# A change to a kernel

A Trainium2 kernel in Tile. Each change is traced through the code before it is run; then its result is given, and at the end why.

## The inputs

From the reference program:

~~~python
D_MODEL = 1024
BATCH = 1
SEQ = 512
DEPTH = 1
GDN_HEADS = 8
GDN_DK = 128
GDN_DV = 128
GDN_CONV = 4
GDN_CHUNK = 64
DIL_PATTERN = ((128, 1), (512, 4), (2048, 16))
DIL_HEADS_PER_GROUP = 4
DIL_HD = 128
DIL_BLOCK = 128
N_EXPERTS = 64
TOP_K = 8
N_GROUPS = 8
TOPK_GROUPS = 4
D_EXPERT = 256
D_SHARED = 256
ROUTE_SCALE = 2.5
MOE_TOKEN_BLOCK = 512
EPS = 1e-6
GDN_QK_W = GDN_HEADS * GDN_DK
GDN_V_W = GDN_HEADS * GDN_DV
N_DIL_GROUPS = len(DIL_PATTERN)
DIL_HEADS = N_DIL_GROUPS * DIL_HEADS_PER_GROUP
DIL_W = DIL_HEADS * DIL_HD
DIL_OUT_W = DIL_HEADS_PER_GROUP * DIL_HD
SPLIT_WIDTHS = (GDN_QK_W, GDN_QK_W, GDN_V_W, GDN_V_W, GDN_HEADS, GDN_HEADS,
                DIL_W, DIL_W, DIL_W, D_MODEL, D_MODEL)
IN_W = sum(SPLIT_WIDTHS)
SPLIT_OFFSETS = tuple(sum(SPLIT_WIDTHS[:i + 1]) for i in range(len(SPLIT_WIDTHS) - 1))
kernel_name = "hybrid_gdn_dilated_moe_adaln"
_drawn_inputs = setup_inputs
def setup_inputs(seed: int = 0) -> dict:
    key = jax.random.key(seed)
    ks = jax.random.split(key, 24)
    L, D, E = DEPTH, D_MODEL, N_EXPERTS
    nrm = lambda k, shape, scale: jax.random.normal(k, shape, jnp.float32) * scale
    dt = jnp.exp(jax.random.uniform(ks[7], (L, GDN_HEADS), jnp.float32, math.log(1e-3), math.log(1e-1)))
    return {
        "x": nrm(ks[0], (BATCH, SEQ, D), 1.0),
        "c": nrm(ks[1], (BATCH, D), 1.0),
        "w_ada": nrm(ks[2], (L, D, 6 * D), 0.5 * D ** -0.5),
        "b_ada": nrm(ks[3], (L, 6 * D), 0.02),
        "g_mix": 1.0 + nrm(ks[4], (L, D), 0.05),
        "w_in": nrm(ks[5], (L, D, IN_W), D ** -0.5),
        "gdn_conv_w": nrm(ks[6], (L, GDN_CONV, 2 * GDN_QK_W + GDN_V_W), 0.5),
        "gdn_a_log": jnp.log(jax.random.uniform(ks[8], (L, GDN_HEADS), jnp.float32, 1.0, 16.0)),
        "gdn_dt_bias": dt + jnp.log(-jnp.expm1(-dt)),
        "gdn_norm_g": 1.0 + nrm(ks[9], (L, GDN_DV), 0.05),
        "dil_q_norm_g": 1.0 + nrm(ks[10], (L, DIL_HD), 0.05),
        "dil_k_norm_g": 1.0 + nrm(ks[11], (L, DIL_HD), 0.05),
        "w_up_gdn": nrm(ks[12], (L, GDN_V_W, D), GDN_V_W ** -0.5),
        "w_up_dil": nrm(ks[13], (L, DIL_OUT_W, D), DIL_OUT_W ** -0.5),
        "w_out": nrm(ks[14], (L, D, D), D ** -0.5),
        "g_ffn": 1.0 + nrm(ks[15], (L, D), 0.05),
        "w_router": nrm(ks[16], (L, D, E), D ** -0.5),
        "router_bias": nrm(ks[17], (L, E), 0.01),
        "w_exp_gate": nrm(ks[18], (L, E, D, D_EXPERT), D ** -0.5),
        "w_exp_up": nrm(ks[19], (L, E, D, D_EXPERT), D ** -0.5),
        "w_exp_down": nrm(ks[20], (L, E, D_EXPERT, D), D_EXPERT ** -0.5),
        "w_sh_gate": nrm(ks[21], (L, D, D_SHARED), D ** -0.5),
        "w_sh_up": nrm(ks[22], (L, D, D_SHARED), D ** -0.5),
        "w_sh_down": nrm(ks[23], (L, D_SHARED, D), D_SHARED ** -0.5),
    }
def setup_inputs(seed=0):
    import zlib
    import numpy as np
    out = dict(_drawn_inputs(seed))
    spreads = {}
    factors = {'gdn_norm_g': 3.615, 'dil_q_norm_g': 8.0, 'dil_k_norm_g': 7.662}
    for name, (base, spread) in spreads.items():
        noise = np.random.default_rng([zlib.crc32(name.encode()), seed]).standard_normal(out[name].shape)
        drawn = base * np.exp(spread * noise) if base else spread * noise
        out[name] = __import__('jax').numpy.asarray(drawn.astype(out[name].dtype))
    for name, factor in factors.items():
        out[name] = (out[name] * factor).astype(out[name].dtype)
    return out
~~~

## The kernel

This version passes the check below. Parts that the changes do not touch are left out, as marked.

~~~python
from contextlib import ExitStack
import concourse.bass as bass
import concourse.tile as tile
from concourse import mybir
from concourse._compat import with_exitstack
from concourse.masks import make_identity
F32 = mybir.dt.float32
F32R = mybir.dt.float32r
BF16 = mybir.dt.bfloat16
I32 = mybir.dt.int32
AF = mybir.ActivationFunctionType
ALU = mybir.AluOpType
AX = mybir.AxisListType
PSUM = bass.MemoryType.PSUM
DRAM = bass.MemoryType.DRAM
P = 128
# ... lines 17 to 22 stand in the diff
DK = 128
HALF = 2
E = 64
NS = 2
NPAIR = (E - NS) // 2
NO = 3
NQ = NPAIR + NS + NO
# ... lines 30 to 39 left out
class Fixed:
    def __init__(self, tiles):
        self.tiles = tiles
        self.turn = {tag: 0 for tag in tiles}
    def tile(self, shape, dt, name=None, tag=None, bufs=None):
        ts = self.tiles[tag]
        self.turn[tag] += 1
        return ts[(self.turn[tag] - 1) % len(ts)]
def take(pool, specs):
    tiles = {}
    for tag, (shape, dt, bufs) in specs.items():
        tiles[tag] = []
        for _ in range(bufs):
            t = pool.tile(shape, dt, name="fx", tag=tag, bufs=bufs)
            tiles[tag].append(t)
    return Fixed(tiles)
class Builder:
    def __init__(self, ctx, tc, A, out, dbg=None, stop=None):
# ... lines 58 to 60 left out
        self.ring = ctx.enter_context(tc.tile_pool(name="ring", bufs=2))
# ... lines 62 to 96 left out
        for last in self.chain:
# ... lines 98 to 122 left out
    def mm3(self, out, ls, rs, kd, part=None):
# ... lines 124 to 131 left out
    def transpose(self, out, in_):
        n = in_.shape[0]
        return self.nc.tensor.transpose(out=out, in_=in_, identity=self.ident[:n, :n]).ins
# ... lines 135 to 138 left out
    def constants(self):
# ... lines 140 to 148 left out
        nc.gpsimd.affine_select(self.incl, self.ones, pattern=[[1, P]], compare_op=ALU.is_ge, fill=0.0, base=0,
                                channel_multiplier=-1)
# ... lines 151 to 157 left out
        th = c.tile([P, KD], F32, name="cth")
        nc.scalar.activation(th, cc, AF.Tanh, scale=0.5)
        nc.vector.scalar_tensor_tensor(th, th, 1.0, cc, op0=ALU.add, op1=ALU.mult)
        self.cs = c.tile([P, KD], F32, name="cs")
# ... lines 162 to 164 left out
        ps = self.ps_tp()
# ... lines 166 to 174 left out
        ps = self.ps_tp()
# ... lines 176 to 200 left out
    def ada_columns(self, pool, idx, b, ps):
        nc = self.nc
        w = self.ada_load(idx * D + b * 256)
        cs = lambda k: self.cs[:, k : k + 1]
# ... lines 205 to 234 left out
    def input_stage(self, pool):
# ... lines 236 to 261 left out
        turn = [0]
# ... lines 263 to 276 left out
        def modulated(b):
# ... lines 278 to 282 left out
            for k in (2 * b, 2 * b + 1):
                xk = xnT[k // 4][:, k % 4, :]
# ... lines 285 to 322 left out
        self.pe, self.waiting, self.chain, self.free = [pe], [], iter(()), True
    def gate_weights(self, pool):
        nc, A = self.nc, self.A
        wr = pool.tile([P, KD, 16], F32, name="wba", tag="gb", bufs=2)
# ... lines 327 to 334 left out
        ps = self.early[2]
# ... lines 336 to 376 left out
    def gdn_sums(self, pool, t48, gf):
# ... lines 378 to 380 left out
        last = nc.tensor.matmul(pg[:, 32:64], self.ones, gf, start=True, stop=True)
# ... lines 382 to 393 left out
        def rows():
# ... lines 395 to 403 left out
    def conv_silu(self, pool, ps, col, out):
# ... lines 405 to 410 left out
        th = pool.tile([P, T], F32, name="cth2", tag="cth2", bufs=1)
        nc.scalar.activation(th, y, AF.Tanh)
        nc.vector.scalar_tensor_tensor(out, th, 1.0, y, op0=ALU.add, op1=ALU.mult)
# ... lines 414 to 523 left out
    def gdn_decay(self, h, gb, x, out):
        nc = self.nc
        ps = self.ps_tp()
        for c in range(NT):
            cs = slice(c * P, (c + 1) * P)
# ... lines 529 to 533 left out
    def gdn_solve(self, pool):
# ... lines 535 to 539 left out
        for j in range(31):
            n, w = 31 - j, j + 1
            pr = self.ring.tile([P, 256], F32, name="bp", tag="acc", bufs=2)
            pv = pr[:, : n * w].rearrange("s (i c) -> s i c", c=w)
# ... lines 544 to 563 left out
    def gdn_inverse(self, pool, dq0, pair):
# ... lines 565 to 576 left out
        def second(hh):
            us = slice(hh * NT, hh * NT + NT)
            p2, p3 = bank(), bank()
# ... lines 580 to 607 left out
    def gdn_recur(self, pool, pair):
# ... lines 609 to 614 left out
        for c in range(NT):
            cs = slice(c * P, (c + 1) * P)
            rho, qs, xs = [vn[:, hh * NT + c, :] for hh, _ in heads], {}, {}
# ... lines 618 to 628 left out
            for hh, h in heads:
                pb = self.ps_sm()
                last = mm(pb[:, 0:P], uu[:, hh * NT + c, :], rho[hh], start=True, stop=True)
                xs[hh] = pool.tile([P, P], F32, name="xs", tag="xs", bufs=2)
# ... lines 633 to 656 left out
        for hh, h in heads:
# ... lines 658 to 667 left out
            ov = vn[:, hh * NT : (hh + 1) * NT, :]
            nc.vector.tensor_tensor(ov, ov, m[:, :, None].to_broadcast([P, NT, P]), op=ALU.mult)
    def gdn_chain(self, pool, dq0, pair):
# ... lines 671 to 675 left out
        for last in self.gdn_recur(pool, pair):
# ... lines 677 to 681 left out
        for hh in range(HALF):
            ov = vn[:, hh * NT : (hh + 1) * NT, :]
            nc.vector.tensor_mul(ov, ov, self.zs[pair][:, :, hh * P : (hh + 1) * P])
    def gdn(self, dq0):
        nc, tc = self.nc, self.tc
        with tc.tile_pool(name="gdn", bufs=1, side="right", reuse_waits="tile") as pool:
# ... lines 688 to 740 left out
    def dil_project(self, pq, g, pr):
# ... lines 742 to 754 left out
        def turn(kind, dst, i2, qn):
# ... lines 756 to 759 left out
            if g:
                ov = dst.rearrange("p h (r l) -> p h r l", r=4)[:, :, :, i2 * 64 : i2 * 64 + 64]
                iv = pt.rearrange("p (h l r) -> p h r l", h=2, r=4)
            else:
                ov = dst[:, :, i2 * 256 : i2 * 256 + 256]
# ... lines 765 to 797 left out
    def dil_attend(self, pool, g, pr, qT, kT, vv):
# ... lines 799 to 801 left out
        parts = {}
        def scores(i2):
            sc = pool.tile([P, 512], F32, name="sc", tag="sc", bufs=2)
            ps = self.ps_sm()
            if g:
                xs = slice(i2 * 4, i2 * 4 + 4)
                s3 = sc.rearrange("p (x t) -> p x t", t=P)
                p3 = ps.rearrange("p (x t) -> p x t", t=P)
# ... lines 810 to 815 left out
            else:
                xs = slice(i2 * 2, i2 * 2 + 2)
                lo = P if i2 == 0 else 0
                s3 = sc.rearrange("p (x t) -> p x t", t=256)[:, :, lo:256]
                p3 = ps.rearrange("p (x t) -> p x t", t=256)[:, :, lo:256]
# ... lines 821 to 835 left out
        def turn(i2):
            xs, keys, sc = parts[i2]
# ... lines 838 to 846 left out
        def values(i2):
            xs, keys, pT = parts[i2]
            n = len(keys)
            po = self.ps_sm().rearrange("p (x t) -> p x t", t=P)
# ... lines 851 to 870 left out
        nc.gpsimd.affine_select(m0, z, pattern=[[1, 256]], compare_op=ALU.is_ge, fill=-BIG, base=0,
                                channel_multiplier=-1)
        nc.gpsimd.affine_select(m0, m0, pattern=[[-1, 256]], compare_op=ALU.is_ge, fill=-BIG, base=P,
                                channel_multiplier=1)
# ... lines 875 to 880 left out
        nc.gpsimd.iota(r4, pattern=[[0, 4], [1, 32]], base=0, channel_multiplier=0)
        nc.gpsimd.iota(rp, pattern=[[0, 4], [0, 32]], base=0, channel_multiplier=1)
# ... lines 883 to 924 left out
    def dil_mix(self, pool, pr):
        nc = self.nc
        st, so = [s[pr] for s in self.st], [s[pr] for s in self.so]
        og = [o[:, pr] for o in self.og]
        w1, w2 = self.dil_weights(pool, "s", [so[0], st[1], st[2]], (1, 2))
        for hf in range(2):
            xs = slice(4 * hf, 4 * hf + 4)
# ... lines 932 to 937 left out
        for hf in range(2):
            xs = slice(4 * hf, 4 * hf + 4)
# ... lines 940 to 943 left out
        for hh in range(2):
# ... lines 945 to 967 left out
    def dilated(self, ypool, dq0):
        nc, tc = self.nc, self.tc
        qkv = self.first
        with tc.tile_pool(name="dil", bufs=1, side="right", reuse_waits="tile") as pool:
# ... lines 972 to 990 left out
    def merge(self, pool):
# ... lines 992 to 999 left out
        for m2 in range(4):
            cs = slice(m2 * 256, m2 * 256 + 256)
            parts = [[None, None], [None, None]]
# ... lines 1003 to 1008 left out
                    t = pool.tile([P, T], F32, name="gt", tag="gt%d" % a, bufs=2)
# ... lines 1010 to 1028 left out
    def meta_constants(self, late):
        nc, c = self.nc, self.meta
        A = self.A
        wr = self.raw4()[:, 0 : KD * E].rearrange("p (k e) -> p k e", e=E)
        nc.sync.dma_start(wr, A["w_router"][0].rearrange("(p k) e -> p k e", k=KD))
        self.wr = late.tile([P, KD, 2, E], F32R, name="wr", tag="wr", bufs=1)
# ... lines 1035 to 1043 left out
        onesb = c.tile([P, P], BF16, name="onesb")
        nc.vector.memset(onesb, 1.0)
        self.onesb = onesb
# ... lines 1047 to 1049 left out
        nc.gpsimd.iota(io, pattern=[[1, P]], base=0, channel_multiplier=0)
# ... lines 1051 to 1054 left out
        self.rows = c.tile([P, NT], I32, name="rows")
        nc.gpsimd.iota(self.rows, pattern=[[P, NT]], base=0, channel_multiplier=1)
        self.ipf = c.tile([P, 1], F32, name="ipf")
# ... lines 1058 to 1070 left out
        self.pre = c.tile([P, NT + 1, E], BF16, name="pre")
        nc.gpsimd.memset(self.pre[:, 0, :], 0.0)
        self.pre2 = c.tile([P, NT + 1, 2, NPAIR], BF16, name="pre2")
        nc.gpsimd.memset(self.pre2[:, 0], 0.0)
        tb = self.opool.tile([P, 1024], F32, name="tb", tag="o4", bufs=4)
        self.comb = tb[:, 0:256].rearrange("p (i e) -> p i e", e=E)
        self.posm = tb[:, 256 : 256 + NT * NQ].rearrange("p (i q) -> p i q", q=NQ)
# ... lines 1078 to 1098 left out
    def route(self, a, b):
        nc, n = self.nc, b - a
        th = self.thr[:, a:b]
# ... lines 1102 to 1128 left out
        for i in range(a, b):
            nc.vector.tensor_tensor(self.pre[:, i + 1, :], self.pre[:, i, :], self.maskb[:, i, :], op=ALU.add)
        nc.vector.tensor_scalar(th, th, 1.0, 1e-30, op0=ALU.add, op1=ALU.max)
        for i in range(n):
            nc.vector.scalar_tensor_tensor(self.comb[:, a + i], th[:, i], 1.0, mask[:, i], op0=ALU.mult, op1=ALU.mult,
# ... lines 1134 to 1136 left out
        nc.vector.tensor_tensor(self.comb[:, a:b], self.comb[:, a:b], sm[:, :, 0:1].to_broadcast([P, n, E]),
# ... lines 1138 to 1145 left out
    def positions(self):
        nc = self.nc
        qs = slice(NPAIR, NPAIR + NS)
        self.split3([self.rv[:, :, qs, 3 + x] for x in range(3)], self.comb[:, :, 0:NS],
                    self.sp3[:, :, 0, 0:NS])
        ps = self.ps_tp()
        o = ps[:, 0 : NT * NS].rearrange("p (i q) -> p i q", q=NS)
        nc.tensor.matmul(o, self.strict, self.maskb[:, :, 0:NS], start=True, stop=False)
        nc.tensor.matmul(o, self.onesb, self.pre[:, 0:NT, 0:NS], start=False, stop=True)
        nc.vector.scalar_tensor_tensor(self.posm[:, :, qs], o, 1.0, self.maskb[:, :, 0:NS], op0=ALU.add,
                                       op1=ALU.mult)
    def pair_experts(self):
        nc, c = self.nc, self.meta
        pc = self.ps_tp()
        nc.tensor.matmul(pc[0:E, 0:1], self.pre[:, NT, :], self.onesb[:, 0:1], start=True, stop=True)
        nc.tensor.matmul(pc[0:E, 1 : 1 + E], self.onesb[:, 0:E], self.pre[:, NT, :], start=True, stop=True)
# ... lines 1162 to 1165 left out
        nc.vector.scalar_tensor_tensor(kr, kr, kc, self.ones[0:E, 0:E], op0=ALU.is_gt, op1=ALU.mult, accum_out=rank)
# ... lines 1167 to 1169 left out
        nc.tensor.matmul(pi[0:1, 0 : 2 * NQ], self.ipf[0:E], self.perm.rearrange("e s q -> e (s q)"),
# ... lines 1171 to 1173 left out
    def pair_weights(self):
        nc, c = self.nc, self.meta
        ct = self.dq0.tile([P, T], F32, name="ct", tag="qn", bufs=1)[0:E].rearrange("e (i t) -> e i t", t=P)
        pt = self.ps_tp()
        for i in range(NT):
            self.transpose(pt[0:E, i * P : (i + 1) * P], self.comb[:, i, :])
        nc.scalar.copy(ct, pt[0:E].rearrange("e (i t) -> e i t", t=P))
        n2 = 2 * NPAIR
        pw = self.ps_tp()
        for i in range(NT):
            nc.tensor.matmul(pw[:, i * n2 : (i + 1) * n2], ct[:, i, :], self.perm[:, :, 0:NPAIR], start=True, stop=True)
        w4 = pw[:, 0 : NT * n2].rearrange("p (i s q) -> p i s q", i=NT, s=2)
        nc.scalar.copy(self.wab, w4)
        mk = self.mk = c.tile([P, NT, 2, NPAIR], BF16, name="mk")
        nc.vector.tensor_single_scalar(mk, w4, 0.0, op=ALU.not_equal)
        nc.vector.tensor_tensor(mk[:, :, 0], mk[:, :, 0], mk[:, :, 1], op=ALU.is_gt)
    def pair_rows(self):
        nc, c, mk = self.nc, self.meta, self.mk
        n2 = 2 * NPAIR
        pre = self.pre2
        for i in range(NT):
            nc.vector.tensor_tensor(pre[:, i + 1], pre[:, i], mk[:, i], op=ALU.add)
        po = self.ps_tp()
        o = po[:, 0 : NT * n2]
        o4 = o.rearrange("p (i s q) -> p i s q", i=NT, s=2)
        flat = lambda x: x.rearrange("p i s q -> p (i s q)")
        nc.tensor.matmul(o, self.strict, flat(mk), start=True, stop=False)
        nc.tensor.matmul(o, self.onesb, flat(pre[:, 0:NT]), start=False, stop=True)
        cnt = po[:, NT * n2 : NT * n2 + n2]
        nc.tensor.matmul(cnt, self.onesb, pre[:, NT].rearrange("p s q -> p (s q)"), start=True, stop=True)
# ... lines 1204 to 1212 stand in the diff
            self.split3([rw[:, :, s, :, x] for x in range(3)], self.wab[:, :, s], u[:, :, s])
    def over_rows(self):
# ... lines 1215 to 1222 stand in the diff
            nc.vector.tensor_tensor(self.rv[:, :, qs, 3 + 3 * s : 6 + 3 * s], self.rv[:, :, s * NO : s * NO + NO, 3:6],
                                    ov[:, :, s, :, None].to_broadcast([P, NT, NO, 3]), op=ALU.mult)
        ps = self.ps_tp()
        flat = lambda x: x.rearrange("p i q -> p (i q)")
        nc.tensor.matmul(ps[:, 0 : NT * NO], self.strict, flat(mo), start=True, stop=False)
        for i in range(1, NT):
            nc.tensor.matmul(ps[:, i * NO : NT * NO], self.onesb, flat(mo[:, 0 : NT - i]), start=False,
                             stop=(i == NT - 1))
        o = ps[:, 0 : NT * NO].rearrange("p (i q) -> p i q", q=NO)
        nc.vector.scalar_tensor_tensor(self.posm[:, :, qs], o, 1.0, mo, op0=ALU.add, op1=ALU.mult)
    def split_flat(self, src, hi, lo):
        nc = self.nc
        for j in range(2):
            s = slice(j * 1024, j * 1024 + 1024)
            raw = self.raw4()
            nc.sync.dma_start(raw, src[:, s])
            nc.scalar.copy(hi[:, s], raw)
            nc.vector.tensor_sub(lo[:, s], raw, hi[:, s].bitcast(F32))
        return hi, lo
    def output_stage(self, late, ypool, dq0):
# ... lines 1243 to 1249 left out
        gt1 = t4("dq", "gt1")
        nc.sync.dma_start(gt1, self.modd[0].partition_broadcast(P))
        nc.vector.tensor_scalar_mul(gt1, gt1, 0.5)
# ... lines 1253 to 1260 left out
        wa = [self.split8(wo[:, :, b * 256 : b * 256 + 256], KD, 256) for b in range(2)]
        wb = [self.hpool.tile([P, KD, T], F32R, name="wob%d" % s, tag="t16", bufs=2) for s in range(2)]
        for b in range(2):
            cs = slice(b * 256, b * 256 + 256)
            for j in range(2):
                ks = slice(4 * j, 4 * j + 4)
                raw = self.raw4().rearrange("p (k n) -> p k n", n=256)
                nc.sync.dma_start(raw, wo[:, ks, 512 + b * 256 : 768 + b * 256])
                nc.scalar.copy(wb[0][:, ks, cs], raw)
                nc.vector.tensor_sub(wb[1][:, ks, cs], raw, wb[0][:, ks, cs].bitcast(F32))
        ss = [[self.meta.tile([P, 1], F32, name="ss%d%d" % (i, n), tag="ss%d%d" % (i, n), bufs=1) for n in range(2)]
              for i in range(NT)]
        def half(i, n):
            ls = lambda s, k: mT[s][k // 4][:, k % 4, i * P : (i + 1) * P]
            ps = self.ps_mm()
            if n == 0:
                for b in range(2):
                    self.mm3(ps[:, b * 256 : b * 256 + 256], ls, lambda s, k: wa[b][s][:, k, :], KD)
            else:
                self.mm3(ps, ls, lambda s, k: wb[s][:, k, :], KD)
            t = wt[:, (i + n) % 2]
            cs = slice(n * 512, n * 512 + 512)
            x2 = self.x2[:, i, cs]
            nc.vector.tensor_mul(t, ps, gt1[:, cs])
            nc.vector.tensor_add(x2, x2, t)
            junk = dq0.tile([P, T], BF16, name="j2", tag="qn", bufs=1)
            nc.scalar.activation(junk, x2, AF.Square, scale=float(D) ** -0.5, accum_out=ss[i][n])
            if n == 1:
                nc.scalar.dma_start(self.acc[i * P : (i + 1) * P, :], self.x2[:, i, :])
        xs = {}
        wt = self.opool.tile([P, 2, T], F32, name="wt", tag="o4", bufs=4)
# ... lines 1292 to 1303 left out
        def turn(i):
            hp = hps[i]
            if 1 <= i <= 2:
                x = late.tile([P, 2, 2, 4, P], F32R, name="xs", tag="mT0%d" % (i - 1), bufs=1)
                xh, xl = [[x[:, s, kk] for kk in range(2)] for s in range(2)]
            else:
                xh, xl = [[late.tile([P, 4, P], F32R, name="xs", tag="gt%d" % s, bufs=2) for _ in range(2)]
                          for s in range(2)]
            for kk in range(2):
                pt = self.ps_mm() if i % 2 else self.ps_tp()
                for j in range(4):
                    k = kk * 4 + j
                    self.transpose(pt[:, j * P : (j + 1) * P], hp[:, k * P : (k + 1) * P])
                p3 = pt.rearrange("p (k t) -> p k t", t=P)
                nc.scalar.copy(xh[kk], p3)
                nc.vector.tensor_sub(xl[kk], p3, xh[kk].bitcast(F32))
            xs[i] = lambda s, k: (xh, xl)[s][k // 4][:, k % 4, :]
        def router(i):
            lg = self.ps_sm()
            for k in range(KD):
                parts = [(lg[:, 0 : 2 * E], 0, self.wr[:, k]), (lg[:, 0:E], 1, self.wr[:, k, 0])]
                for m, (o, s, r) in enumerate(parts if k < KD - 1 else parts[::-1]):
                    nc.tensor.matmul(o, xs[i](s, k), r, start=(k + m == 0), stop=(k + m == KD))
# ... lines 1327 to 1329 left out
            self.hold = nc.scalar.activation(t, t, AF.Tanh, scale=0.5).ins
        ths = {}
        def shared_up(i):
            au = self.ps_sm()
            for a in range(2):
                self.mm3(au[:, a * 256 : a * 256 + 256], xs[i],
                         lambda s, k: sgu[a][s][:, k * 256 : k * 256 + 256], KD)
            ths[i] = self.gated(((self.meta, "sh_t", 2) if i < 2 else (self.ring, "acc", 2),), au, 1.0)
        def shared_down(i):
            hh = self.turned((None, (late, "sh_h", 1), (late, "sh_l", 1)), ths[i])
            y = dq0.tile([P, D], F32, name="ysh", tag="dv", bufs=1) if i % 2 else wt.rearrange("p n t -> p (n t)")
            for n in range(2):
# ... lines 1342 to 1344 left out
                cs = slice(n * 512, n * 512 + 512)
                nc.vector.tensor_mul(y[:, cs], ps, self.gt2[:, cs])
            self.scatter(self.rows[:, i : i + 1], y)
# ... lines 1348 to 1353 left out
        sgu = [self.split_flat(A[n][0].rearrange("(p k) f -> p (k f)", k=KD), *t)
# ... lines 1355 to 1358 left out
        turn(0)
        norm(1)
        half(3, 1)
        turn(1)
# ... lines 1363 to 1366 left out
        turn(2)
        router(1)
        turn(3)
# ... lines 1370 to 1375 left out
        self.expert_tiles(late, dq0)
        def slots():
            self.group_slots(0)
            shared_up(2)
            self.pair_experts()
            shared_up(3)
            self.pair_weights()
            shared_down(0)
# ... lines 1384 to 1393 stand in the diff
            shared_down(3)
# ... lines 1395 to 1400 stand in the diff
        th = p.tile([P, 256], F32, name="sw_t", tag=tag, bufs=bufs)
        self.gate_ins = [nc.scalar.activation(th, au[:, 0:256], AF.Silu).ins,
                         nc.vector.scalar_tensor_tensor(th, th, comb, au[:, 256:512], op0=ALU.mult, op1=ALU.mult).ins]
        return th
# ... lines 1405 to 1412 stand in the diff
            self.turn_ins = [nc.scalar.copy(hh, ps[:, 0:256].rearrange("p (j t) -> p j t", t=P)).ins]
            return hh
        p, tag, bufs = pools[1]
        hi = p.tile([P, 2, P], F32R, name="sw_h", tag=tag, bufs=bufs)
        p, tag, bufs = pools[2]
        lo = p.tile([P, 2, P], F32R, name="sw_l", tag=tag, bufs=bufs)
        p3 = ps[:, 0:256].rearrange("p (j t) -> p j t", t=P)
        self.turn_ins = [nc.scalar.copy(hi, p3).ins, nc.vector.tensor_sub(lo, p3, hi.bitcast(F32)).ins]
# ... lines 1421 to 1430 left out
    def make_jobs(self):
        self.jobs = [(NPAIR + e, [(e, 0)]) for e in range(NS)]
        self.pairs = []
        def weights(s, u):
            self.pairs.append(s * NQ + u)
            return NS + len(self.pairs) - 1
        q = 0
        for u in range(2 * NO, NPAIR):
            if u - 2 * NO in TRIPLES:
                v = q + NO
                b, a, c, d = weights(1, q), weights(0, q), weights(0, v), weights(1, v)
                self.jobs += [(q, [(b, 1), (a, 0)]), (NPAIR + NS + q, [(a, 0), (c, 1)]), (v, [(c, 0), (d, 1)])]
                q += 1
            self.jobs.append((u, [(weights(0, u), 0), (weights(1, u), 1)]))
    def group(self, k):
        if k < NS:
            return 0, 0, NS
        g = (k - NS) // 4
        return g + 1, NS + 4 * g, min(NS + 4 * g + 4, len(self.jobs))
    def tile_slot(self, k, eng, ps=None):
        nc = self.nc
        q = self.jobs[k][0]
        g, first, end = self.group(k)
# ... lines 1454 to 1460 left out
        sums = self.slot(place, lambda i: (self.posm[:, i, q : q + 1], self.rv[:, i, q, :]), eng, self.iota1)
        def rest():
            sums()
            if ps is None:
                nc.scalar.copy(m[:, x, :], bank[0])
            elif k + 1 == end:
                nc.scalar.copy(m.rearrange("p k x -> p (k x)"), ps[:, 0 : 9 * (end - first)])
# ... lines 1468 to 1471 left out
        ps = self.ps_tp()
# ... lines 1473 to 1477 left out
        nc.vector.scalar_tensor_tensor(m[:, :, 0], m[:, :, 2], self.npad, m[:, :, 0], op0=ALU.mult, op1=ALU.add)
        nc.vector.tensor_scalar(idx, m[:, :, 0], self.pad, None, op0=ALU.add)
        w = m[:, :, 3:9].rearrange("p k (s x) -> p k s x", x=3)
        nc.vector.tensor_tensor(cmb, w[:, :, :, 0], w[:, :, :, 1], op=ALU.add)
        nc.vector.tensor_tensor(cmb, cmb, w[:, :, :, 2], op=ALU.add)
# ... lines 1483 to 1494 stand in the diff
            nc.gpsimd.memset(x, 0.0)
            self.xg.append(x)
        self.wt, self.wd = [None] * 2, [None] * 4
        self.ys = []
    def weight_set(self, w):
        t = self.wt
        if t[w % 2] is None:
            wpool, tag = ((self.hpool, "t16"), (self.ypool, "y16"))[w % 2]
            t[w % 2] = [wpool.tile([P, 2, 2, 4, 256], F32R, name="w" + tag, tag=tag, bufs=2) for _ in range(2)]
        return t[w % 2]
    def down_tile(self, w):
        t = self.wd
        if t[w % 4] is None:
            tag = ("hi8", "lo8")[w % 2]
# ... lines 1509 to 1515 stand in the diff
        return self.raws[x]
    def gate_up_weights(self, w, load):
        nc = self.nc
        g = self.weight_set(w)
        for j in range(2):
            for a in range(2):
                raw = self.raw_tile()
                load(raw, a, j)
                def split(a=a, j=j, raw=raw):
                    rv = raw.rearrange("p (k f) -> p k f", f=256)
                    gh, gl = [g[j][:, s, a] for s in range(2)]
                    with ExitStack() as c:
                        for i in ([self.hold] if w == 1 and self.hold else self.turn_ins if w >= 3 else
                                  self.gate_ins if w == 2 and j == 1 else []):
                            c.enter_context(self.tc.issue_after(i))
                        nc.scalar.copy(gh, rv)
                    with self.tc.issue_after(self.gate_ins[1] if w == 2 else self.norm_ins) if w == 2 and j == 1 or (
# ... lines 1533 to 1538 left out
    def down_weights(self, w, load):
        d = self.down_tile(w)
        for j in range(2):
            load(d[:, j * 1024 : j * 1024 + 1024], 2, j)
    def gather(self, n, idx):
        xg = self.xg[n % 2]
        ap = bass.IndirectOffsetOnAxis(ap=idx, axis=0)
        self.gather_ins = self.nc.gpsimd.indirect_dma_start(out=xg, out_offset=None, in_=self.h2d, in_offset=ap,
                                                            bounds_check=T - 1, oob_is_err=False).ins
        return xg
    def scatter(self, idx, y):
        self.nc.gpsimd.indirect_dma_start(out=self.acc, out_offset=bass.IndirectOffsetOnAxis(ap=idx, axis=0), in_=y,
# ... lines 1551 to 1576 stand in the diff
        return au
    def down(self, ps, hh, w, first, last):
        nc = self.nc
        d = self.down_tile(w)
        for k in range(2):
# ... lines 1582 to 1588 stand in the diff
        slots, rows, x, out = {}, {}, {}, {}
        sw = ((self.ring, "acc", 2), (self.fx, "sw_f", 2))
        def begin(n):
            if n < len(tiles):
                slots[n] = prepare(n)
                rows[n] = self.gather(n, slots[n][0])
                ahead(n)
        def weights(kind, w):
            if w in final:
                kind(w, lambda raw, a, j: load(w, raw, a, j))
        def finish(e, hh):
            n, a, w, _ = flat[e]
            if a == 0:
                out[n] = [self.ps_mm(), self.ps_mm()]
            last = a == len(tiles[n]) - 1
            self.down(out[n], hh, w, a == 0, last)
            if last:
                y = self.ytile()
                for h in range(2):
                    cs = slice(h * 512, h * 512 + 512)
                    nc.vector.tensor_mul(y[:, cs], out[n][h], self.gt2[:, cs])
                del out[n]
                self.scatter(slots[n][0], y)
# ... lines 1612 to 1614 left out
        if between[0]:
            between[0]()
        begin(0)
        begin(1)
        if between[1]:
            between[1]()
        x[0] = self.tile_rows(rows.pop(0))
        weights(self.gate_up_weights, 1)
        self.hold = None
        weights(self.down_weights, 0)
        th = None
        for e, (n, a, w, s) in enumerate(flat):
            if a == 0 and e:
                begin(n + 2)
            if a == len(tiles[n]) - 1 and n + 1 < len(tiles):
                x[n + 1] = self.tile_rows(rows.pop(n + 1))
            hh = []
            def mid():
                if e:
                    hh.append(self.turned(sw, th))
# ... lines 1635 to 1642 stand in the diff
                weights(self.gate_up_weights, w + 2)
            if e == 0:
                weights(self.down_weights, 1)
                if between[2]:
                    between[2]()
                begin(2)
            if e:
                finish(e - 1, hh[0])
            if e == 1 and between[3]:
                between[3]()
        finish(len(flat) - 1, self.turned(sw, th))
# ... lines 1654 to 1662 left out
    def experts(self, between):
# ... lines 1664 to 1666 left out
        def prepare(n):
# ... lines 1668 to 1670 left out
        def load(w, raw, a, j):
            if w < NS:
                with self.behind():
                    self.load_ins = nc.sync.dma_start(raw, self.wexp[a][w][:, j * 1024 : j * 1024 + 1024]).ins
            else:
                u = self.pairs[w - NS]
                self.dyn_load(w, self.wi[:, u : u + 1], raw, a, j)
        def ahead(n):
            if n >= 2 and n + 4 < len(self.jobs):
                with self.tc.issue_after(self.gather_ins):
# ... lines 1681 to 1687 stand in the diff
        if (a, j) == (0, 0):
            with self.behind():
                self.xreg[w % 2] = nc.values_load(number, engines=(mybir.EngineType.SP,), min_val=0, max_val=E - 1)
        src = self.wexp[a][bass.ds(self.xreg[w % 2], 1), :, j * 1024 : j * 1024 + 1024]
        with self.behind():
            self.load_ins = nc.sync.dma_start(raw, src.rearrange("o p f -> p (o f)")).ins
    def behind(self):
# ... lines 1695 to 1709 stand in the diff
        ids = c.tile([NQ, 2], F32, name="o_ids")
        nc.vector.tensor_scalar(ids[:, 0:1], self.ipf[0:NQ], -float(NPAIR), 0.0, op0=ALU.add, op1=ALU.max)
        nc.vector.scalar_tensor_tensor(ids[:, 0:1], self.ipf[0:NQ], NPAIR + NS - 0.5, ids[:, 0:1], op0=ALU.is_lt,
                                       op1=ALU.mult)
        nc.vector.memset(ids[:, 1:2], 0.0)
# ... lines 1715 to 1726 stand in the diff
        cum = c.tile([NQ, 1], F32, name="o_cum")
        nc.vector.tensor_copy(cum, pc[0:NQ, 0:1])
        tot = c.tile([P, 1], I32, name="o_tot")
        nc.vector.tensor_copy(tot, pc[:, 1:2])
        un = c.tile([P, NJ], F32, name="o_un")
        nc.vector.tensor_copy(un, self.iota[:, 0:NJ])
        self.blocks = []
        for b in (4, 3, 2, 1, 0):
# ... lines 1735 to 1740 left out
            ws = slice(w0, w0 + (1 << b))
            nc.vector.tensor_scalar(un[:, ws], un[:, ws], hf, -float(w0), op0=ALU.add, op1=ALU.add)
        r = c.tile([NQ, 2 * NJ], F32, name="o_r")
        nc.vector.tensor_scalar(r[:, 0:NJ], un[0:NQ, :], cum, None, op0=ALU.is_ge)
        nc.vector.tensor_scalar_mul(r[:, NJ : 2 * NJ], r[:, 0:NJ], ext)
# ... lines 1746 to 1751 left out
        nc.vector.tensor_scalar(bu, bu, 1.0, float(P), op0=ALU.add, op1=ALU.mult)
        oh = c.tile([NQ, NJ], F32, name="o_ohj")
        nc.vector.tensor_scalar(oh, eu[0:NQ], self.ipf[0:NQ], None, op0=ALU.is_equal)
# ... lines 1755 to 1763 left out
    def extra_slot(self, u):
# ... lines 1765 to 1767 left out
        pos = c.tile([P, NT], F32, name="o_pos", tag="o_pos", bufs=2)
        sel = self.raw_tile()
        s3 = sel[:, 0 : NT * NQ].rearrange("p (i q) -> p i q", q=NQ)
        nc.vector.tensor_tensor(s3, self.posm, oh[:, None, :].to_broadcast([P, NT, NQ]), op=ALU.mult)
        nc.vector.tensor_reduce(pos, s3, axis=AX.X, op=ALU.add)
        nc.vector.tensor_scalar(pos, pos, self.bu[:, u : u + 1], None, op0=ALU.subtract)
        rv = c.tile([P, NT, 9], BF16, name="o_rv", tag="o_rv", bufs=2)
        rw = c.tile([P, NT, 9], F32, name="o_rw", tag="o_rw", bufs=2)
        for i in range(NT):
            s2 = sel[:, 256 : 256 + 9 * NQ].rearrange("p (x q) -> p x q", q=NQ)
            nc.vector.tensor_tensor(s2, self.rv[:, i].rearrange("p q x -> p x q"),
                                    oh[:, None, :].to_broadcast([P, 9, NQ]), op=ALU.mult)
# ... lines 1780 to 1784 left out
        ps = self.ps_tp()[:, 0:9]
        self.slot(lambda: ps, lambda i: (pos[:, i : i + 1], rv[:, i, :]), nc.gpsimd, self.iota1)()
        nc.scalar.copy(m[:, 0, :], ps)
        self.slot_out(m, idx, cmb)
        return idx, cmb[:, 0]
    def overflow(self):
        nc, tc = self.nc, self.tc
        ps = [P, 512]
# ... lines 1793 to 1798 left out
        def block(b, w0):
            n = nc.values_load(self.bits[:, b : b + 1], min_val=0, max_val=16)
            with tc.If(n > 0):
                self.run([[(2 * x, 0), (2 * x + 1, 1)] for x in range(1 << b)], lambda x: self.extra_slot(w0 + x),
# ... lines 1803 to 1808 left out
def hybrid_kernel(ctx, tc, A, out, dbg=None, stop=None):
# ... lines 1810 to 1821 left out
    b.meta = ctx.enter_context(tc.tile_pool(name="meta", bufs=1, reuse_waits="tile"))
    late = ctx.enter_context(tc.tile_pool(name="late", bufs=1, side="right", reuse_waits="tile"))
# ... lines 1824 to 1844 left out
~~~

## The check

Each version is built for the chip and then run in the instruction-level simulator with its race detector on. The run must end, and the outputs must be finite and agree with the reference within bounds. A version can fail by a data race, a semaphore race, a deadlock, NaN or inf, wrong values, a read of memory that it has not written, or a refusal by the build. The simulator fills memory that was never written with NaN and refuses most reads of bytes that still belong to an earlier tile. Tile gives a tile its slot at its first write; tiles of one tag take their slots in the order in which the code first writes them, while other ready work may be reordered; a deadlock over slots is found when the kernel is built. The race detector takes semaphore waits and drains, with what follows from them, as order. Queue order serves between TensorE's matmuls and transposes, except in the row-tile case below; on another engine it does not order a compute instruction's write after an earlier compute instruction's read, whatever the distance. It also counts as data races, when nothing orders them, two engines on one PSUM bank and 32-partition quadrant, reads included; two matmuls from different row tiles of one tiling mode into one bank and quadrant; and two Pool instructions in which different Q7 cores both read or both write the same 16 partitions, the cores being counted from each operand's start partition. A wait on an engine's compute instruction covers its earlier compute instructions. Most reads of SBUF or PSUM bytes last written under another tensor's name are refused, padding included.

## Change 1, to the kernel above

~~~diff
--- before.py
+++ after.py
@@ -17,6 +17,7 @@
 T = 512
 D = 1024
 KD = D // P
+M = 64
 NT = T // P
 EPS = 1e-6
 H = 8
@@ -1204,9 +1205,17 @@
         u = self.sp3
         nc.vector.scalar_tensor_tensor(u, o4, 1.0, mk, op0=ALU.add, op1=ALU.mult)
         pos = self.posm[:, :, 0:NPAIR]
-        cb = cnt[:, NPAIR:n2]
-        nc.vector.tensor_tensor(pos, mk[:, :, 0], cb[:, None, :].to_broadcast([P, NT, NPAIR]), op=ALU.mult)
+        cb = c.tile([P, 2, NPAIR], F32, name="cb")
+        nc.vector.tensor_scalar(cb[:, 0], cnt[:, NPAIR:n2], float(M), None, op0=ALU.min)
+        nc.vector.tensor_scalar(cb[:, 1], cnt[:, NPAIR:n2], -float(M), 0.0, op0=ALU.add, op1=ALU.max)
+        bc = lambda x: cb[:, x : x + 1].to_broadcast([P, NT, NPAIR])
+        nc.vector.tensor_tensor(pos, mk[:, :, 0], bc(0), op=ALU.mult)
         nc.vector.tensor_tensor(pos, pos, u[:, :, 0], op=ALU.add)
+        t = u[:, :, 0]
+        nc.vector.scalar_tensor_tensor(t, pos, P + 0.5, bc(1), op0=ALU.is_gt, op1=ALU.mult)
+        nc.vector.tensor_tensor(pos, pos, t, op=ALU.add)
+        nc.vector.tensor_scalar(t, u[:, :, 1], M + 0.5, float(P - M), op0=ALU.is_gt, op1=ALU.mult)
+        nc.vector.tensor_tensor(pos, pos, t, op=ALU.add)
         nc.vector.tensor_tensor(pos, pos, u[:, :, 1], op=ALU.add)
         rw = self.rv[:, :, 0:NPAIR, 3:9].rearrange("p i q (s x) -> p i s q x", x=3)
         for s in range(2):
@@ -1215,8 +1224,11 @@
         nc, c = self.nc, self.meta
         qs = slice(NPAIR + NS, NQ)
         ov = c.tile([P, NT, 2, NO], BF16, name="ov")
-        nc.vector.tensor_single_scalar(ov, self.posm[:, :, 0 : 2 * NO].rearrange("p i (s q) -> p i s q", s=2), P + 0.5,
-                                       op=ALU.is_gt)
+        po = self.posm[:, :, 0 : 2 * NO].rearrange("p i (s q) -> p i s q", s=2)
+        mb = self.mk[:, :, 1, 0 : 2 * NO].rearrange("p i (s q) -> p i s q", s=2)
+        nc.vector.tensor_single_scalar(ov, po, P + 0.5, op=ALU.is_gt)
+        nc.vector.tensor_tensor(ov, ov, mb, op=ALU.is_gt)
+        nc.vector.scalar_tensor_tensor(po, ov, 0.5, po, op0=ALU.is_lt, op1=ALU.mult)
         mo = self.mo = c.tile([P, NT, NO], BF16, name="mo")
         nc.vector.tensor_tensor(mo, ov[:, :, 0], ov[:, :, 1], op=ALU.max)
         for s in range(2):
@@ -1384,10 +1396,8 @@
             self.pair_rows()
             shared_down(1)
         def rest():
-            xl = late.tile([P, 4, 4, P], F32R, name="xl", tag="mT00", bufs=1)
-            self.fx.tiles["xl"] = [xl[:, x] for x in range(4)]
-            rx = late.tile([P, 2, 1024], F32, name="rx", tag="mT01", bufs=1)
-            self.raws[8:10] = [rx[:, x] for x in range(2)]
+            xx = [late.tile([P, 2, 4, 2, P], F32R, name="xx", tag="mT0%d" % x, bufs=1) for x in range(2)]
+            self.fx.tiles["xx"] = [xx[x // 2][:, x % 2] for x in range(4)]
         def pairs():
             shared_down(2)
             self.group_slots(NS)
@@ -1395,6 +1405,20 @@
         self.experts((slots, rest, pairs, self.over_rows))
     def swiglu(self, pools, au, comb):
         return self.turned(pools, self.gated(pools, au, comb))
+    def gated_second(self, pools, au, comb):
+        nc = self.nc
+        p, tag, bufs = pools[0]
+        th = p.tile([P, 256], F32, name="sw_t", tag=tag, bufs=bufs)[0:M]
+        part = self.fx.tile([P, T], F32, tag="part")[0:M]
+        both = self.fx.tile([P, T], F32, tag="sum")[0:M]
+        nc.scalar.copy(part, au[M : 2 * M])
+        for j in range(2):
+            cs = slice(j * 256, j * 256 + 256)
+            nc.vector.tensor_add(both[:, cs], au[0:M, cs], part[:, cs])
+        self.gate_ins = [nc.scalar.activation(th, both[:, 0:256], AF.Silu).ins,
+                         nc.vector.scalar_tensor_tensor(th, th, comb[0:M], both[:, 256:512], op0=ALU.mult,
+                                                        op1=ALU.mult).ins]
+        return th
     def gated(self, pools, au, comb):
         nc = self.nc
         p, tag, bufs = pools[0]
@@ -1405,8 +1429,14 @@
     def turned(self, pools, th):
         nc = self.nc
         ps = self.ps_sm()
+        rows = th.shape[0]
         for j in range(2):
-            self.transpose(ps[:, j * P : (j + 1) * P], th[:, j:256:2])
+            self.transpose(ps[:, j * P : j * P + rows], th[:, j:256:2])
+        if rows < P:
+            hh = self.fx.tile([P, 2, P], F32, tag="sw_s")
+            pv = ps[:, 0:256].rearrange("p (j t) -> p j t", t=P)[:, :, 0:rows]
+            self.turn_ins = [nc.scalar.copy(hh[:, :, 0:rows], pv).ins]
+            return hh
         if len(pools) == 2:
             p, tag, bufs = pools[1]
             hh = p.tile([P, 2, P], F32, name="sw_f", tag=tag, bufs=bufs)
@@ -1483,12 +1513,14 @@
     def expert_tiles(self, late, dq0):
         nc = self.nc
         rx = [late.tile([P, 2, 1024], F32, name="rx", tag="mT1%d" % x, bufs=1) for x in range(2)]
-        self.raws = [rx[x // 2][:, x % 2] for x in range(4)] + [None] * 6
+        self.raws = [rx[x // 2][:, x % 2] for x in range(4)] + [None] * 4
         self.turn = 0
-        sw = late.tile([P, 2, 2, P], F32, name="sw", tag="wr", bufs=1)
-        self.fx = Fixed({"xh": [late.tile([P, 4, P], F32R, name="xh", tag="gt%d" % (x // 2), bufs=2) for x in range(4)],
-                         "xl": [], "sw_f": [sw[:, x] for x in range(2)]})
-        self.fx.turn["xl"] = 0
+        sw = late.tile([P, 4, 2, P], F32, name="sw", tag="wr", bufs=1)
+        nc.gpsimd.memset(sw[:, 2:4], 0.0)
+        self.fx = Fixed({"part": [late.tile([P, T], F32, name="part", tag="gt0", bufs=2) for _ in range(2)],
+                         "sum": [late.tile([P, T], F32, name="sum", tag="gt1", bufs=2) for _ in range(2)],
+                         "sw_f": [sw[:, x] for x in range(2)], "sw_s": [sw[:, 2 + x] for x in range(2)]})
+        self.fx.turn["xx"] = 0
         self.xg = []
         for tag in ("dq", "dk"):
             x = dq0.tile([P, D], F32, name="xg", tag=tag, bufs=1)
@@ -1509,7 +1541,7 @@
             t[w % 4] = self.ring.tile([P, 2048], F32, name="wd", tag=tag, bufs=2)
         return t[w % 4]
     def raw_tile(self):
-        x = self.turn % 10
+        x = self.turn % 8
         self.turn += 1
         if self.raws[x] is None:
             self.raws[x] = self.raw4()
@@ -1551,26 +1583,32 @@
                                           in_offset=None, bounds_check=T - 1, oob_is_err=False, compute_op=ALU.add)
     def tile_rows(self, xg):
         nc = self.nc
-        xh, xl = [[self.fx.tile([P, 4, P], F32R, tag=tag) for _ in range(2)] for tag in ("xh", "xl")]
+        xx = [self.fx.tile([P, 4, 2, P], F32R, tag="xx") for _ in range(2)]
         for kk in range(2):
             pt = self.ps_tp()
             for j in range(4):
                 k = kk * 4 + j
                 self.transpose(pt[:, j * P : (j + 1) * P], xg[:, k * P : (k + 1) * P])
             p3 = pt.rearrange("p (k t) -> p k t", t=P)
-            nc.scalar.copy(xh[kk], p3)
-            nc.vector.tensor_sub(xl[kk], p3, xh[kk].bitcast(F32))
-        return xh, xl
-    def gate_up(self, x, w, mid):
+            nc.scalar.copy(xx[kk][:, :, 0], p3)
+            nc.vector.tensor_sub(xx[kk][:, :, 1], p3, xx[kk][:, :, 0].bitcast(F32))
+        return xx
+    def gate_up(self, x, w, mid, second=False):
         nc = self.nc
         g = self.weight_set(w)
         au = self.ps_sm()
         o = au.rearrange("p (a f) -> p a f", a=2)
         for k in range(KD):
-            if k == 5:
+            if k == (6 if second else 5):
                 mid()
-            l = [x[s][k // 4][:, k % 4, :] for s in range(2)]
             r = [g[k // 4][:, s, :, k % 4, :] for s in range(2)]
+            xk = x[k // 4][:, k % 4]
+            if second:
+                parts = [(o, xk[:, :, 0:M], r[0]), (o[0:M], xk[:, 0, 0:M], r[1])]
+                for m, (oo, l, rr) in enumerate(parts if k < KD - 1 else parts[::-1]):
+                    nc.tensor.matmul(oo, l, rr, start=(k + m == 0), stop=(k + m == KD))
+                continue
+            l = [xk[:, s] for s in range(2)]
             nc.tensor.matmul(o, l[0], r[0], start=(k == 0), stop=False)
             nc.tensor.matmul(o, l[0], r[1], start=False, stop=False)
             nc.tensor.matmul(o, l[1], r[0], start=False, stop=(k == KD - 1))
@@ -1582,7 +1620,7 @@
             for n in range(2):
                 c = k * D + n * 512
                 nc.tensor.matmul(ps[n], hh[:, k, :], d[:, c : c + 512], start=first and k == 0, stop=last and k == 1)
-    def run(self, tiles, prepare, load, ahead=lambda n: None, between=(None,) * 4):
+    def run(self, tiles, prepare, load, ahead=lambda n: None, between=(None,) * 4, seconds=()):
         nc = self.nc
         flat = [(n, a, w, s) for n, ws in enumerate(tiles) for a, (w, s) in enumerate(ws)]
         final = {w: e for e, (n, a, w, s) in enumerate(flat)}
@@ -1635,8 +1673,9 @@
                 for split in self.pending:
                     split()
                 self.pending = []
-            au = self.gate_up(x[n], w, mid)
-            th = self.gated(sw, au, slots[n][1][:, s : s + 1])
+            second = w in seconds
+            au = self.gate_up(x[n], w, mid, second)
+            th = (self.gated_second if second else self.gated)(sw, au, slots[n][1][:, s : s + 1])
             if e >= 2 and final[flat[e - 2][2]] == e - 2:
                 weights(self.down_weights, flat[e - 2][2] + 2)
             if final[w] == e:
@@ -1681,7 +1720,8 @@
                     later.append(self.tile_slot(n + 4, nc.vector))
             if n == 16:
                 self.extra_table()
-        self.run([ws for _, ws in self.jobs], prepare, load, ahead, between)
+        seconds = [NS + x for x, u in enumerate(self.pairs) if u >= NQ]
+        self.run([ws for _, ws in self.jobs], prepare, load, ahead, between, seconds)
         self.overflow()
     def dyn_load(self, w, number, raw, a, j):
         nc = self.nc
@@ -1695,15 +1735,18 @@
         return self.tc.issue_after(self.load_ins) if self.load_ins else ExitStack()
     def extra_table(self):
         nc, c = self.nc, self.meta
-        cu = c.tile([P, NQ], BF16, name="o_cu")
-        nc.vector.tensor_tensor(cu[:, 0:NPAIR], self.pre2[:, NT, 0], self.pre2[:, NT, 1], op=ALU.add)
-        nc.vector.tensor_copy(cu[:, NPAIR : NPAIR + NS], self.pre[:, NT, 0:NS])
-        co = cu[:, NPAIR + NS : NQ]
+        cu = c.tile([P, 2, NQ], BF16, name="o_cu")
+        nc.vector.tensor_tensor(cu[:, 0, 0:NPAIR], self.pre2[:, NT, 0], self.pre2[:, NT, 1], op=ALU.add)
+        nc.vector.tensor_copy(cu[:, 0, NPAIR : NPAIR + NS], self.pre[:, NT, 0:NS])
+        nc.vector.memset(cu[:, 1], 0.0)
+        nc.vector.tensor_copy(cu[:, 1, 0:NPAIR], self.pre2[:, NT, 1])
+        co = cu[:, 0, NPAIR + NS : NQ]
         nc.vector.tensor_tensor(co, self.mo[:, 0], self.mo[:, 1], op=ALU.add)
         for i in range(2, NT):
             nc.vector.tensor_tensor(co, co, self.mo[:, i], op=ALU.add)
         ps = self.ps_tp()
-        nc.tensor.matmul(ps[0:NQ, 0:1], cu, self.onesb[:, 0:1], start=True, stop=True)
+        for s in range(2):
+            nc.tensor.matmul(ps[0:NQ, 3 * s : 3 * s + 1], cu[:, s], self.onesb[:, 0:1], start=True, stop=True)
         for s in range(2):
             nc.tensor.matmul(ps[0:NQ, 1 + s : 2 + s], self.perm[:, s], self.ipf[0:E],
                              start=True, stop=True)
@@ -1715,12 +1758,16 @@
         nc.vector.tensor_add(ids, ids, ps[0:NQ, 1:3])
         ext = c.tile([NQ, 1], F32, name="o_ext")
         t = c.tile([NQ, 2], F32, name="o_t")
-        nc.vector.tensor_scalar(ext, ps[0:NQ, 0:1], P + 0.5, None, op0=ALU.is_gt)
-        nc.vector.tensor_scalar(t[:, 0:1], ps[0:NQ, 0:1], 2 * P + 0.5, None, op0=ALU.is_gt)
-        nc.vector.tensor_scalar(t[:, 1:2], ps[0:NQ, 0:1], 3 * P + 0.5, None, op0=ALU.is_gt)
+        last = c.tile([NQ, 1], F32, name="o_last")
+        nc.vector.scalar_tensor_tensor(last, self.ipf[0:NQ], 2 * NO - 0.5, ps[0:NQ, 0:1], op0=ALU.is_gt, op1=ALU.mult)
+        nc.vector.tensor_scalar_add(t[:, 0:1], ps[0:NQ, 3:4], float(P - M))
+        nc.vector.scalar_tensor_tensor(t[:, 0:1], ps[0:NQ, 3:4], M + 0.5, t[:, 0:1], op0=ALU.is_gt, op1=ALU.mult)
+        nc.vector.tensor_tensor(last, last, t[:, 0:1], op=ALU.max)
+        nc.vector.tensor_scalar(ext, last, P + 0.5, None, op0=ALU.is_gt)
+        nc.vector.tensor_scalar(t[:, 0:1], last, 2 * P + 0.5, None, op0=ALU.is_gt)
+        nc.vector.tensor_scalar(t[:, 1:2], last, 3 * P + 0.5, None, op0=ALU.is_gt)
         nc.vector.tensor_add(ext, ext, t[:, 0:1])
         nc.vector.tensor_add(ext, ext, t[:, 1:2])
-        nc.vector.scalar_tensor_tensor(ext, self.ipf[0:NQ], 2 * NO - 0.5, ext, op0=ALU.is_gt, op1=ALU.mult)
         pc = self.ps_tp()
         nc.tensor.matmul(pc[0:NQ, 0:1], self.incl[0:NQ, 0:NQ], ext, start=True, stop=True)
         nc.tensor.matmul(pc[:, 1:2], self.ones[0:NQ, :], ext, start=True, stop=True)
~~~

### Trace

1. The hunks in order.
 - `M = 64` is added.
 - `pair_rows`: new tile `cb` in `meta`; `posm[:, :, 0:NPAIR]` is rebuilt, with `u[:, :, 0]` reused as `t`.
 - `over_rows`: `ov` is masked by `mk`; `posm` of the first 6 pairs is partly zeroed.
 - `rest`: `xl`/`rx` become two `xx` tiles on `mT00`, `mT01`.
 - `gated_second` is new: `part`, `sum`, `au` halves.
 - `turned`: a 64-row path into `sw_s`.
 - `expert_tiles`: `raws` 10 to 8, `sw` doubled plus a Pool memset, `gt0`/`gt1` hold `part`/`sum`.
 - `tile_rows`/`gate_up`: hi and lo are interleaved, with a packed stationary operand.
 - `run`/`experts`: `seconds`.
 - `extra_table`: `cu` doubled, PSUM column 3 used, new tile `o_last`.

2. Positions. `cnt[:, NPAIR:n2]` is the count c1 of the s=1 experts. `cb[:, 0]` = min(c1, 64) and `cb[:, 1]` = max(c1-64, 0). With c1=70, c0=70, the s=1 tokens have u1 = 1..70; those above 64.5 gain 64, giving 1..64 and 129..134. The s=0 tokens get 64+u0 = 65..134; those above 128.5 gain 6, giving 65..128 and 135..140. No slot is used twice and none is skipped. With c1=10, s=0 starts at 11. A token in neither has u=0 and pos=0. A token in both has `mk[:, :, 0]` cleared by `is_gt`, so it sits among the s=1 rows. Thus the s=1 rows of the first tile fit in slots 1..64.

3. Is `u[:, :, 0]` still needed when `t` overwrites it? The add of `u[:, :, 0]` into `pos` precedes `t`, and `u[:, :, 1]` is not touched. The later `split3` gets `u[:, :, s]` as its last argument, as before, after every read of the counts. Closed. `cb` is written in both halves before `bc(0)` and `bc(1)`, with one PSUM input per instruction. It is 248 bytes.

4. `over_rows`. `ov` = pos > 128.5 and not `mk1`; then pos is multiplied by `ov < 0.5`. The s=0-only overflow tokens go to the NO jobs through `mo`, and their own position becomes 0, so the extras cannot take them again. The s=1 overflow of q<6 keeps 129.. for the extras. Could zeroing harm a slot match already issued or issued later? The match for a first tile covers 128 positions through `iota1`; a position above 128 and a position of 0 (used for absent tokens) both mean no row. `mk` was written in `pair_weights`, earlier in the code.

5. `extra_table`. `cu[:, 1]` is zeroed, then filled from `pre2[:, NT, 1]`, so PSUM column 3 is c1. For q>=6 `last` = max(c0+c1, c1+64 if c1>64.5). With 70/70 it is max(140, 134) = 140, the end found in step 2; with 10/70 it is 134, also right. For q<6 only the c1 term remains, matching step 4. The four PSUM columns 0, 3, 1, 2 are each single start/stop groups; `first_mm` clears bits and not data, as the Trainium skill's PSUM page states. `scalar_tensor_tensor` has one PSUM input in both uses. c1 above 448 would pass 512 and lose rows; against a mean load of 64 tokens per expert that is remote.

6. `seconds`. `pairs` holds s*NQ+u, so `u >= NQ` means s=1. In a triple, `b` and `d` are s=1; `a` and `c` are s=0. The overflow job `[(a, 0), (c, 1)]` contains neither `b` nor `d`, so its full 128 rows are computed. The extras' `run` passes no `seconds`, so s=1 overflow rows get all rows.

7. `gate_up` packed. `xk` is [P, 2, P]; `xk[:, :, 0:M]` gives 2 x 64 = 128 columns: hi rows to output partitions 0..63, lo rows to 64..127. The second matmul adds hi x wlo on 0..63. Flags: k=0, m=0 starts; k=1..6 neither; k=7 is reversed, so the 64-column one runs first and the full one at k+m=8 stops. The start covers all four quadrants, so the 64-row matmul accumulates. Both use K=128 from partition 0, hence one row tile. The sum hi·whi + lo·whi + hi·wlo equals the old three terms.

8. Is the stationary operand with two free dimensions legal? Its dims are steps 128 and 1 along one partition, within the 4-D layout the SBUF page describes, and dim 0 steps one row. Whether the builder insists on a flat stationary is not shown; the skill names no such limit. This stays the main residual risk.

9. `gated_second`. ACT copies `au[64:128]` to `part[0:64]`; both starts are quadrant-aligned. DVE then reads `au[0:64]` with `part[0:64]`: one PSUM and one SBUF input, both at partition 0. The add waits for `part`, and it uses quadrants 0-1 against ACT's 2-3. `both` is written in columns 0:256 and 256:512 before Silu and the multiply read them. `comb[0:M]` matches. Rows 0..63 beyond c1 carry an s=1 weight of 0.

10. `turned`. `th` has 64 rows, so `ident[:64, :64]` serves and the output is [128, 64] at columns 0 and 128. The copy writes `hh[:, :, 0:64]`; `down` reads `hh[:, k, :]` over 128 columns. Who writes 64..127? `nc.gpsimd.memset(sw[:, 2:4], 0.0)`, and no later line touches them, so rows 64..127 add zero to the accumulated output.

11. The slot of `sw`: 4x2x128x4 = 4096 bytes; `wr` is 8x2x64x4 = 4096. The memset waits for the router's reads of `wr`; no router call appears in the printed code from `expert_tiles` on, and the routing results are needed there. No cycle through the Pool queue follows.

12. Tags. `xx` is 2x4x2x128x4 = 8192 bytes, the size of the `turn(1)`/`turn(2)` tiles on `mT00`/`mT01`. `shared_up(2)` runs in `slots`, ahead of `rest`, and the first `tile_rows` follows `between[1]()`, so `fx.tiles["xx"]` exists by then. `part` and `sum` are 2048 bytes, as the `gt` tiles are; `turn(3)`'s readers finish in `shared_up(3)`. Two `xx` per call from four gives alternate tiles, so tile n and n+1 never share.

13. `raws` down to 8: can a load overwrite a raw not yet split? Sets 0 and 1 take 4 each; the `hold` test for w=1 only works if its split is traced before `self.hold = None`, and set 0's must precede the first matmul that reads it. Later a set takes 4, of which two are pending and are flushed by `mid` before the next set loads; an extra's `sel` takes a fifth. Five of 8 is within the rotation. Indices 4..7 come from `raw4()`, four tiles as before, once `rest` had filled 8 and 9.

14. `mid` at k=6 still precedes the load of w+2 and `finish(e - 1, hh[0])`. `sw_s` rotates over two tiles while each is consumed by the `finish` that follows its `turned`.

15. Weighing: no printed line yields a race, a bad read or a wrong count. The riskiest new access is `down` reading columns 64..127 of `sw_s`, closed by the memset; next is the two-dimensional stationary operand, which only a builder rule out of view could refuse. The forecast is a pass.

Verdict before the run: it passes the check (chance of passing: 77 in 100).

### Result

The version was refused by the build.

~~~text
AssertionError: matmul: the stationary operand (lhsT) lowers to [[2048, 128], [128, 2], [1, 64]], which must be a [K, M] pattern with exactly one free dimension (got 3 dims including the partition dim); slice or rearrange lhsT so its free dims merge (the compiler back end: "RHS AP can only have one free dimension")
  line 1405, in output_stage: self.experts((slots, rest, pairs, self.over_rows))
  line 1724, in experts: self.run([ws for _, ws in self.jobs], prepare, load, ahead, between, seconds)
  line 1677, in run: au = self.gate_up(x[n], w, mid, second)
  line 1609, in gate_up: nc.tensor.matmul(oo, l, rr, start=(k + m == 0), stop=(k + m == KD))
~~~

## Trying a fix

Step 8 named this risk: `xk[:, :, 0:M]` in `gate_up` lowers to `[128, 2], [1, 64]`, two free dimensions that cannot merge; one is allowed. Full rows need hi and lo unbroken, so a contiguous copy is required; adding in place on `part` frees both `gt1` tiles for it.

~~~diff
--- before.py
+++ after.py
@@ -1411,5 +1411,5 @@
         th = p.tile([P, 256], F32, name="sw_t", tag=tag, bufs=bufs)[0:M]
         part = self.fx.tile([P, T], F32, tag="part")[0:M]
-        both = self.fx.tile([P, T], F32, tag="sum")[0:M]
+        both = part
         nc.scalar.copy(part, au[M : 2 * M])
         for j in range(2):
@@ -1519,5 +1519,5 @@
         nc.gpsimd.memset(sw[:, 2:4], 0.0)
         self.fx = Fixed({"part": [late.tile([P, T], F32, name="part", tag="gt0", bufs=2) for _ in range(2)],
-                         "sum": [late.tile([P, T], F32, name="sum", tag="gt1", bufs=2) for _ in range(2)],
+                         "pk": [late.tile([P, 4, P], F32R, name="pk", tag="gt1", bufs=2) for _ in range(2)],
                          "sw_f": [sw[:, x] for x in range(2)], "sw_s": [sw[:, 2 + x] for x in range(2)]})
         self.fx.turn["xx"] = 0
@@ -1599,4 +1599,10 @@
         au = self.ps_sm()
         o = au.rearrange("p (a f) -> p a f", a=2)
+        pk = []
+        if second:
+            for kk in range(2):
+                t = self.fx.tile([P, 4, P], F32R, tag="pk")
+                nc.vector.tensor_copy(t.rearrange("p k (s m) -> p k s m", s=2), x[kk][:, :, :, 0:M].bitcast(F32))
+                pk.append(t)
         for k in range(KD):
             if k == (6 if second else 5):
@@ -1605,5 +1611,6 @@
             xk = x[k // 4][:, k % 4]
             if second:
-                parts = [(o, xk[:, :, 0:M], r[0]), (o[0:M], xk[:, 0, 0:M], r[1])]
+                pl = pk[k // 4][:, k % 4]
+                parts = [(o, pl, r[0]), (o[0:M], pl[:, 0:M], r[1])]
                 for m, (oo, l, rr) in enumerate(parts if k < KD - 1 else parts[::-1]):
                     nc.tensor.matmul(oo, l, rr, start=(k + m == 0), stop=(k + m == KD))
~~~

Each `pl` is 128 adjacent columns, hi then lo, so the refused matmul gets one free dimension. A `pk` tile takes 2048 bytes, as `sum` did, and is filled just before the matmuls that read it, hence never replaced early. The in-place add reads and writes the same elements. New risks are the copy's wait on the previous packed matmuls and a fault in the not yet built `extra_table`; a pass is likelier. Chance of passing: 77 in 100.

The patched version passed the check.

The run confirms that the refusal is gone and that the rest builds and passes the check; it was not run on a chip. The patch cures the fault: packed columns are now adjacent. It gives up the separate `sum` tiles and adds two VectorE copies per 64-row job, which must wait for the previous packed matmuls. They could stand earlier, after those matmuls. The in-place add was not tested alone. The try calls a contiguous copy required, which is too strong: separate matmuls on `xk[:, 0, 0:M]` and `xk[:, 1, 0:M]`, untried here, would each have one free dimension too, at the price of the packing.

## Why change 1 failed

The deciding rule comes from the build: the stationary operand of a matmul without a DoubleRow `perf_mode` lowers to the partition dimension and one free dimension. Two free dimensions merge only where the outer step equals the inner step times the inner count, and taking half of each block leaves a gap. Before the change `x[s][k // 4][:, k % 4, :]` was one unbroken run, so the rule was never touched.

On a chip. The build refuses this version, so no program exists and nothing reaches a chip.

The trace in hindsight. Step 8 went wrong. It reached the right operand, "steps 128 and 1 along one partition", and let it stand because it fits "the 4-D layout the SBUF page describes". It left open whether the builder insists on a flat stationary and called this the main residual risk, yet a general operand encoding was taken as enough to go on. What the code showed was a new form: the printed stationary slices with plain indices, such as `ct[:, i, :]`, `hh[:, k, :]` and the old `x[s][k // 4][:, k % 4, :]`, are all one run. Step 15 ranked the risk second, behind the `sw_s` memset, although a build refusal would be met before any run, and its forecast of a pass was wrong.

Step 7's sum and flags agree with the printed loop, and the patched version keeps them; its operand form is what failed.

To carry over. When a change packs two sub-blocks into one matmul's stationary operand, write its lowered step and count pairs and check that the free dimensions merge into one, that is, that the outer step equals the inner step times the inner count; if not, lay the blocks side by side first or give each its own matmul.
